# A change to a kernel

A Trainium2 kernel in raw Bass. Each change is traced through the code before it is run; then its result is given, and at the end why.

## The inputs

From the reference program:

~~~python
D_MODEL = 2048
BATCH = 1
SEQ = 512
DEPTH = 1
PLE_DIM = 256
D_CONV = D_MODEL // 2
CONV_K = 3
D_REC = D_MODEL // 2
HG_HEAD_DIM = 128
HG_HEADS = D_REC // HG_HEAD_DIM
HG_VDIM = D_REC // HG_HEADS
CHUNK = 64
EPS = 1e-6
LB_FLOOR = 1e-30
IN_SPLITS = [D_CONV, D_CONV, D_CONV, D_CONV,
             D_REC, D_REC, D_REC, D_REC,
             D_MODEL, D_MODEL]
IN_COLS = sum(IN_SPLITS)
ATTN_WIDTH = D_MODEL // 2
HEAD_DIM_ATTN = 128
N_HEADS_ATTN = ATTN_WIDTH // HEAD_DIM_ATTN
DILATION_PATTERNS = ((128, 1), (512, 4), (2048, 16))
RET_WIDTH = D_MODEL // 2
N_HEADS_RET = 4
RET_V_DIM = RET_WIDTH // N_HEADS_RET
RET_QK_DIM = RET_V_DIM // 2
RET_CHUNK = 128
MIX_WIDTH = ATTN_WIDTH + RET_WIDTH
IN_SPLIT_SIZES = (ATTN_WIDTH, ATTN_WIDTH, ATTN_WIDTH, ATTN_WIDTH,
                  N_HEADS_RET * RET_QK_DIM, N_HEADS_RET * RET_QK_DIM, RET_WIDTH, RET_WIDTH)
IN_PROJ_WIDTH = sum(IN_SPLIT_SIZES)
NORM_EPS = 1e-6
MASK_VALUE = -1e30
_drawn_inputs = setup_inputs
def setup_inputs(seed=0):
    out = dict(first_inputs(seed))
    for name, value in second_inputs(seed + 1).items():
        if name != "x":
            out[name + "_2"] = value
    return out
def setup_inputs(seed=0):
    import zlib
    import numpy as np
    out = dict(_drawn_inputs(seed))
    spreads = {}
    factors = {'norm_mix_g': 3.964,
     'hg_norm_g': 8.0,
     'ple_norm_g': 8.0,
     'final_norm_g': 2.703,
     'norm_gain_2': 8.0,
     'b_ada_2': 3.572,
     'final_gain_2': 2.844}
    for name, (base, spread) in spreads.items():
        noise = np.random.default_rng([zlib.crc32(name.encode()), seed]).standard_normal(out[name].shape)
        drawn = base * np.exp(spread * noise) if base else spread * noise
        out[name] = __import__('jax').numpy.asarray(drawn.astype(out[name].dtype))
    for name, factor in factors.items():
        out[name] = (out[name] * factor).astype(out[name].dtype)
    return out
~~~

## The kernel

This version passes the check below. Parts that the changes do not touch are left out, as marked.

~~~python
from collections import deque
import numpy as np
import concourse.bass as bass
from concourse import mybir
F32 = mybir.dt.float32
F32R = mybir.dt.float32r
F16 = mybir.dt.float16
U16 = mybir.dt.uint16
ALU = mybir.AluOpType
ACT = mybir.ActivationFunctionType
S = 512
D = 2048
EPS = 1e-6
LB_FLOOR = 1e-30
LN_SCALE = 1e15
TOEP = 896
LNEXP = "natural_log_exp_and_others"
SIG = "sigmoid_and_others"
NRAW, NSPL = 4, 3
AHEAD = 2
NDENSE = 6
SCALE = 128.0 ** -0.5
VEC = {}
# ... lines 24 to 28 left out
NVEC = _at
class Signal:
    def __init__(self, nc, name, by=1):
        self.sem, self.by, self.n, self.at = nc.alloc_semaphore(name), by, 0, {}
    def step(self, *events):
        self.n += self.by
        for e in events:
            assert e not in self.at, e
            self.at[e] = self.n
        return self.by
class Engine:
    def __init__(self, e):
        self.e, self.met, self.table = e, {}, None
    def wait_ge(self, signal, value):
        if self.met.get(signal, 0) < value:
            self.e.wait_ge(signal.sem, value)
            self.met[signal] = value
    def use(self, table):
        if table != self.table:
            self.e.preload_act_table_set(table)
            self.table = table
# ... lines 50 to 66 left out
def to_pause(part):
    answer = None
    while True:
        try:
            q = part.send(answer)
        except StopIteration:
            return False
        if q is None:
            return True
        answer = yield q
def idle(n):
    for _ in range(n):
        yield
class Turns:
    def __init__(self):
        self.chores, self.specials, self.pace, self.owed = deque(), deque(), 1.0, 0.0
    def piece(self, queue):
        while queue:
            if (yield from to_pause(queue[0])):
                return
            queue.popleft()
    def after_step(self):
        yield from self.piece(self.chores)
        self.owed += self.pace
        while self.owed >= 1:
            self.owed -= 1
            yield from self.piece(self.specials)
    def finish(self, queue):
        while queue:
            yield from self.piece(queue)
class Feed:
    def __init__(self, part):
        self.part, self.n = part, 0
    def upto(self, n):
        while self.n < n:
            self.n += 1
            yield from to_pause(self.part)
GROUPS = []
# ... lines 105 to 107 left out
    def add(name, w, row0, nk, col0):
        GROUPS.append((name, w, row0, nk, col0))
# ... lines 110 to 135 left out
NK = {name: nk for name, _, _, nk, _ in GROUPS}
FIRST = {}
UNITS = []
# ... lines 139 to 143 left out
KORDER = list(range(8, 16)) + list(range(8))
def hi_upto(n, k):
    return min(n + AHEAD if n or k else 0, len(UNITS) - 1) + 1
def lo_upto(n, k):
    return min(hi_upto(n, k), n + AHEAD + k % 2 if n else 3)
def load_upto(n, k):
    return min(lo_upto(n, k) + NRAW, len(UNITS))
def feed_upto(k, nk, ahead):
    return min((k if k < 2 else k - k % 2 + 1) + 1 + ahead, nk)
def build(nc, xT, pT, vec, logits, cst, masks, ident, w_in, w_a, w_b, w_o, w_gate, w_proj,
          w_ada, w_in2, w_out2, out):
    weights = {"w_in": w_in, "w_a": w_a, "w_b": w_b, "w_o": w_o, "w_gate": w_gate, "w_proj": w_proj,
               "w_in2": w_in2, "w_out2": w_out2}
    T, A, V, G, Y = (Engine(e) for e in (nc.tensor, nc.scalar, nc.vector, nc.gpsimd, nc.sync))
    base = 16512
    def sb(name, shape, dt, at):
        return nc.alloc_sbuf_tensor_at(name, [128] + shape, dt, offset=base + at)
    RAW = sb("RAW", [NRAW, 2, 512], F32, 0)
    WH = sb("WH", [NSPL, 2, 512], F32R, 16384)
    WL = sb("WL", [NSPL, 2, 512], F32R, 28672)
    XH = sb("XH", [16, 512], F32R, 40960)
    XL = sb("XL", [16, 512], F32R, 73728)
    C0 = 106496
    ONES = sb("ONES", [128], F32, C0)
    IDN = sb("IDN", [128], F32, C0 + 512)
    MASK = sb("MASK", [8, 128], U16, C0 + 1024)
    VV = sb("V", [NVEC], F32, C0 + 3072)
    MOD = sb("MOD", [48], F32, C0 + 3072 + 4 * NVEC)
    SM = sb("SM", [96], F32, C0 + 3264 + 4 * NVEC)
    LOGI = sb("LOGI", [8], F32, C0 + 3648 + 4 * NVEC)
    W0 = C0 + 3680 + 4 * NVEC
    def vcol(name, j):
        a, w = VEC[name]
        assert j < w
        return VV[:, a + j:a + j + 1]
    def vall(name):
        a, w = VEC[name]
        return VV[:, a:a + w]
    bank = [nc.alloc_psum_tensor(f"bank{i}", [128, 512], F32) for i in range(8)]
    dense = Signal(nc, "dense_matmuls")
    side = Signal(nc, "side_matmuls")
    hi = Signal(nc, "weights_hi")
    lo = Signal(nc, "weights_lo")
    xhi = Signal(nc, "operand_hi")
    xlo = Signal(nc, "operand_lo")
    ev_a = Signal(nc, "bank_read_by_act")
    ev_d = Signal(nc, "bank_read_by_dve")
    act = Signal(nc, "act_work")
    dve = Signal(nc, "dve_work")
    pool = Signal(nc, "pool_work")
    raw = [Signal(nc, f"raw{i}", 16) for i in range(NRAW)]
    ld = {name: Signal(nc, f"load_{name}", 16) for name in
          ("vec", "log", "idn", "msk", "x0", "x1", "x3", "x6", "x10", "xt0", "xt1", "xt2", "xt3", "p", "cst",
           "ada0", "ada1", "ada2", "x3_0", "x3_1", "x3_2", "x3_3")}
    stored = Signal(nc, "out_stored", 16)
    spilled = Signal(nc, "x3_spilled", 16)
    age = list(range(8))
    held = {b: None for b in range(8)}
    banks = {}
    shared = [False]
    def take(n, low, high):
        got = [b for b in age if shared[0] or low <= b < high][:n]
        for b in got:
            age.remove(b)
            age.append(b)
        return got
    def special_bank(key, by, event):
        b = take(1, NDENSE, 8)[0]
        banks[key] = b
        was, held[b] = held[b], (by, event)
        return bank[b], was
    def free_by(name):
        return ev_a if name[0] in ("iv", "cg", "ga", "gb", "proj", "gate", "qr", "kr", "vr", "qa", "ka", "va") else ev_d
    pe_turns, act_turns, dve_turns, sp_turns = Turns(), Turns(), Turns(), Turns()
    def pe_dense(name, xh, xl, ready, swap=False, kmap=None, fed=False, halves=False):
# ... lines 219 to 224 left out
        for k in range(nk):
# ... lines 226 to 231 left out
            for q, i in work:
                kk = kmap[q] if kmap else q
                b = mine[i]
                c = slice(i * 128, i * 128 + 128)
                if swap:
                    pairs = [(xh[:, kk, c], WH[:, s, q % 2]), (xl[:, kk, c], WH[:, s, q % 2]),
                             (xh[:, kk, c], WL[:, s, q % 2])]
                else:
                    pairs = [(WH[:, s, q % 2, c], xh[:, kk]), (WH[:, s, q % 2, c], xl[:, kk]),
                             (WL[:, s, q % 2, c], xh[:, kk])]
                for j, (l, r) in enumerate(pairs):
                    if j == 0:
                        T.wait_ge(hi, (yield hi, n))
                        T.wait_ge(xhi, (yield xhi, (ready, kk)))
                        T.wait_ge(xlo, (yield xlo, (ready, kk)))
                        if q == 0 and gone[i]:
                            T.wait_ge(gone[i][0], (yield gone[i]))
                    if j == 2:
                        T.wait_ge(lo, (yield lo, n))
                    first, final = q == 0 and j == 0, q == nk - 1 and j == 2
                    if halves:
                        nc.tensor.matmul(bank[b][:, 0:256], l, r[:, 0:256], start=first, stop=final,
                                         skip_group_check=True)
                        ins = nc.tensor.matmul(bank[b][:, 256:512], l, r[:, 256:512], start=False, stop=final,
                                               skip_group_check=True)
                    else:
                        ins = nc.tensor.matmul(bank[b][:, :], l, r, start=first, stop=final)
                    done = [(name, i)] * (j == 2 and q == nk - 1)
                    done += [("unit", n)] * (j == 2 and k % 2 == 1 and (q, i) == work[-1])
                    if done:
                        ins.then_inc(dense.sem, dense.step(*done))
            yield from pe_turns.after_step()
    made = {"hi": 0, "lo": 0, "load": 0}
    def act_dense(name, feed=None, ahead=2):
        for k in range(NK[name]):
            n = FIRST[name] + k // 2
            while made["hi"] < hi_upto(n, k):
                m = made["hi"]
                made["hi"] += 1
                A.wait_ge(raw[m % NRAW], (yield raw[m % NRAW], m))
                if m >= NSPL:
                    A.wait_ge(dense, (yield dense, ("unit", m - NSPL)))
                nc.scalar.copy(WH[:, m % NSPL], RAW[:, m % NRAW]).then_inc(hi.sem, hi.step(m))
            if feed:
                yield from feed.upto(feed_upto(k, NK[name], ahead))
            yield from act_turns.after_step()
    def dve_dense(name, feed=None, ahead=2):
        for k in range(NK[name]):
            n = FIRST[name] + k // 2
            while made["lo"] < lo_upto(n, k):
                m = made["lo"]
                made["lo"] += 1
                V.wait_ge(hi, (yield hi, m))
                if m >= NSPL:
                    V.wait_ge(dense, (yield dense, ("unit", m - NSPL)))
                nc.vector.tensor_tensor(WL[:, m % NSPL], RAW[:, m % NRAW], WH[:, m % NSPL].bitcast(F32),
                                        ALU.subtract).then_inc(lo.sem, lo.step(m))
            if feed:
                yield from feed.upto(feed_upto(k, NK[name], ahead))
            yield from dve_turns.after_step()
    def load_unit():
        m = made["load"]
        made["load"] += 1
        w, row, col = UNITS[m]
        if m >= NRAW:
            Y.wait_ge(lo, (yield lo, m - NRAW))
        nc.sync.dma_start(RAW[:, m % NRAW], weights[w][row:row + 256, col:col + 512]
                          .rearrange("(k p) n -> p k n", p=128)
                          ).then_inc(raw[m % NRAW].sem, raw[m % NRAW].step(m))
    def sp_dense(name):
        for k in range(NK[name]):
            n = FIRST[name] + k // 2
            while made["load"] < load_upto(n, k):
                yield from load_unit()
            yield from sp_turns.after_step()
    def ones_sum(out, src, event=None, start=True, stop=True):
        ins = nc.tensor.matmul(out[:, :], ONES[:, :], src, start=start, stop=stop)
        if event:
            ins.then_inc(side.sem, side.step(event))
    def rsqrt_act(key, m, y):
        A.wait_ge(dve, (yield dve, (key, "m")))
        A.use(LNEXP)
        nc.scalar.activation(y, m, ACT.Ln).then_inc(act.sem, act.step((key, "ln")))
        A.wait_ge(act, (yield act, (key, "ln")))
        nc.scalar.activation(y, y, ACT.Exp, scale=-0.5).then_inc(act.sem, act.step((key, "y")))
    def rsqrt_dve(key, scale, m, y, t, eps=EPS):
        V.wait_ge(side, (yield side, (key, "sum")))
        nc.vector.tensor_scalar(m, bank[banks[key]][:, :], scale, eps, ALU.mult, ALU.add
                                ).then_inc(dve.sem, dve.step((key, "m")))
        V.wait_ge(act, (yield act, (key, "y")))
        nc.vector.tensor_tensor(t, y, y, ALU.mult).then_inc(dve.sem, dve.step((key, "t0")))
        V.wait_ge(dve, (yield dve, (key, "t0")))
        nc.vector.scalar_tensor_tensor(out=t, in0=t, scalar=-0.5, in1=m, op0=ALU.mult, op1=ALU.mult
                                       ).then_inc(dve.sem, dve.step((key, "t")))
        V.wait_ge(dve, (yield dve, (key, "t")))
        nc.vector.scalar_tensor_tensor(out=y, in0=t, scalar=1.5, in1=y, op0=ALU.add, op1=ALU.mult
                                       ).then_inc(dve.sem, dve.step((key, "r")))
    X0 = sb("X0", [16, 512], F32, W0)
    XH1 = sb("XH1", [16, 512], F32R, W0 + 32768)
    XL1 = sb("XL1", [16, 512], F32R, W0 + 65536)
    R0 = sb("R0", [512], F32, W0 + 98304)
    SC = sb("SC", [5, 512], F32, 73728 + 11 * 2048)
    xv = xT.rearrange("(k p) s -> p k s", p=128)
    XLOADS = ([0], [1, 2], [3, 4, 5], [6, 7, 8, 9], [10, 11, 12, 13, 14, 15])
    xload = {k: ld[f"x{ks[0]}"] for ks in XLOADS for k in ks}
    LBV, T8, A8, L1P, OML = (SM[:, 8 * i:8 * i + 8] for i in range(5))
    NA8 = SM[:, 40:48]
    LF = sb("LF", [4, 512], F32, W0)
    KK = sb("KK", [4, 512], F32, W0 + 8192)
    Q = sb("Q", [4, 512], F32, W0 + 16384)
    VN = sb("VN", [4, 512], F32, W0 + 24576)
    O = sb("O", [8, 512], F32, W0 + 32768)
    YA = sb("YA", [8, 512], F32, W0 + 49152)
    CGB = sb("CGB", [4, 514], F32, W0 + 65536)
    RR = sb("RR", [512], F32, W0 + 73760)
    EE = sb("EE", [2, 512], F32, W0 + 75808)
    XX = sb("XX", [2, 512], F32, W0 + 79904)
    AT = sb("AT", [2560], F32, W0 + 84000)
    TMP = sb("TMP", [2, 512], F32, W0 + 92192)
    ATD = AT[:, :].rearrange("p (c x) -> p c x", x=640)[:, :, 0:128]
    CH = [slice(128 * c, 128 * c + 128) for c in range(4)]
    def feed_raw_act():
        A.wait_ge(ld["vec"], (yield ld["vec"], 0))
        for k in range(16):
            A.wait_ge(xload[k], (yield xload[k], 0))
            nc.scalar.activation(XH1[:, k], X0[:, k], ACT.Copy, scale=vcol("mix_g", k)
                                 ).then_inc(xhi.sem, xhi.step(("raw", k)))
            if k == 0:
                nc.scalar.activation(SC[:, 2], X0[:, k], ACT.Square).then_inc(act.sem, act.step(("sq0", k)))
            else:
                if k > 2:
                    A.wait_ge(pool, (yield pool, ("acc0", k - 2)))
                nc.scalar.activation(SC[:, k % 2], X0[:, k], ACT.Square).then_inc(act.sem, act.step(("sq0", k)))
            yield
    def feed_raw_dve():
        V.wait_ge(ld["vec"], (yield ld["vec"], 0))
        for k in range(16):
            V.wait_ge(xhi, (yield xhi, ("raw", k)))
            nc.vector.scalar_tensor_tensor(
                out=XL1[:, k], in0=X0[:, k], scalar=vcol("mix_g", k), in1=XH1[:, k].bitcast(F32),
                op0=ALU.mult, op1=ALU.subtract).then_inc(xlo.sem, xlo.step(("raw", k)))
            yield
    def feed_h_act():
        for k in range(16):
            A.wait_ge(dve, (yield dve, ("nrm", k)))
            nc.scalar.activation(XH[:, k], X0[:, k], ACT.Copy, scale=vcol("mix_g", k)
                                 ).then_inc(xhi.sem, xhi.step(("h", k)))
            yield
    def feed_h_dve():
        for k in range(17):
            if k < 16:
                V.wait_ge(dve, (yield dve, ("r0", "r")))
                V.wait_ge(xhi, (yield xhi, ("raw", k)))
                V.wait_ge(xlo, (yield xlo, ("raw", k)))
                nc.vector.tensor_tensor(X0[:, k], X0[:, k], R0[:, :], ALU.mult
                                        ).then_inc(dve.sem, dve.step(("nrm", k)))
# ... lines 388 to 396 left out
    def start_part(eng, bound, norm):
        for n in range(7):
            if eng in raw_feed:
                yield from raw_feed[eng].upto(min(16, 2 * n + 4))
            yield
        if bound:
            yield from bound
        yield
        yield
        yield from norm
        yield
        for n in range(1, 7):
            if eng in h_feed:
                yield from h_feed[eng].upto(n)
            yield
    def norm0_pe():
        b, was = special_bank("r0", dve, ("r0", "m"))
        T.wait_ge(pool, (yield pool, ("acc0", 15)))
        T.wait_ge(dve, (yield dve, "ones"))
        ones_sum(b, SC[:, 2], ("r0", "sum"))
    def bound_act():
        A.wait_ge(dve, (yield dve, "lb0"))
        A.use(LNEXP)
        nc.scalar.activation(T8, T8, ACT.Exp).then_inc(act.sem, act.step("lb_exp"))
        A.wait_ge(dve, (yield dve, "lb_oml"))
        nc.scalar.activation(L1P, OML, ACT.Ln).then_inc(act.sem, act.step("lb_l1p"))
        A.wait_ge(dve, (yield dve, "lb_scaled"))
        nc.scalar.activation(A8, T8, ACT.Ln).then_inc(act.sem, act.step("lb_ln"))
    def bound_dve():
        V.wait_ge(ld["vec"], (yield ld["vec"], 0))
        nc.vector.tensor_tensor(T8, vall("lb"), vall("lb"), ALU.subtract).then_inc(dve.sem, dve.step("lb0"))
        V.wait_ge(act, (yield act, "lb_exp"))
        nc.vector.reciprocal(A8, T8).then_inc(dve.sem, dve.step("lb1"))
        V.wait_ge(dve, (yield dve, "lb1"))
        nc.vector.tensor_tensor(T8, T8, A8, ALU.mult).then_inc(dve.sem, dve.step("lb2"))
        V.wait_ge(dve, (yield dve, "lb2"))
        nc.vector.tensor_tensor(LBV, T8, T8, ALU.subtract).then_inc(dve.sem, dve.step("lb3"))
        V.wait_ge(dve, (yield dve, "lb3"))
        nc.vector.tensor_scalar(LBV, LBV, 0.0, 1.0 - 1e-6, ALU.max, ALU.min).then_inc(dve.sem, dve.step("lb4"))
# ... lines 436 to 444 left out
    FT = [CGB[:, i, 2:514] for i in range(4)]
    FU = [EE[:, 0], EE[:, 1], XX[:, 0], XX[:, 1]]
    def forget_act(half):
# ... lines 448 to 462 left out
        else:
            A.wait_ge(pool, (yield pool, "pad"))
        for i in range(4):
            nc.scalar.activation(FT[i], LF[:, i], ACT.Abs).then_inc(act.sem, act.step(("f_abs", half, i)))
# ... lines 467 to 502 left out
    def forget_dve(half):
# ... lines 504 to 510 left out
        for i in range(4):
            V.wait_ge(dense, (yield dense, (("fl", half), i)))
            src = bank[banks["fl", half][i]][:, :]
            if half:
                nc.vector.tensor_copy(LF[:, i], src).then_inc(ev_d.sem, ev_d.step((("fl", half), i)))
            else:
                nc.vector.tensor_tensor(LF[:, i], src, R0[:, :], ALU.mult
# ... lines 518 to 527 left out
        for i in range(4):
            V.wait_ge(act, (yield act, ("f_ln", half, i)))
            nc.vector.scalar_tensor_tensor(out=FT[i], in0=LF[:, i], scalar=0.0, in1=FT[i], op0=ALU.min,
                                           op1=ALU.subtract).then_inc(dve.sem, dve.step(("f_ls", half, i)))
        V.wait_ge(act, (yield act, "lb_l1p"))
        for i in range(4):
# ... lines 534 to 542 left out
    def late(t, lev):
        h = 1 << (lev - 1)
        return t.rearrange("p (n x) -> p n x", x=2 * h)[:, :, h:]
# ... lines 546 to 598 left out
    def hgrn_act(i, hh):
# ... lines 600 to 615 left out
        for lev in range(1, 10):
            h = 1 << (lev - 1)
            E = EE[:, lev % 2]
            def vw(t):
                return t.rearrange("p (n x) -> p n x", x=2 * h)
# ... lines 621 to 653 left out
    def hgrn_dve(i, hh):
# ... lines 655 to 674 left out
        for lev in range(1, 10):
            h, u = 1 << (lev - 1), lev % 2
            E, X = EE[:, u], XX[:, u]
            n = S // (2 * h)
            def vw(t):
                return t.rearrange("p (n x) -> p n x", x=2 * h)
# ... lines 681 to 715 left out
    YH = sb("YH", [8, 512], F32R, W0)
    YL = sb("YL", [8, 512], F32R, W0 + 16384)
    M = sb("M", [16, 512], F32, W0 + 49152)
    SG = sb("SG", [4, 512], F32, W0 + 81920)
    AST = sb("AST", [3, 512], F32, W0 + 90112)
    ACC = sb("ACC", [2, 512], F32, W0 + 96256)
    CA = SM[:, 48:64]
# ... lines 723 to 739 left out
    def silu_act(name, tmp):
        for i in range(4):
            A.wait_ge(dense, (yield dense, (name, i)))
            if i > 1:
                A.wait_ge(dve, (yield dve, ("silu", name, i - 2)))
            elif name in tmp:
                A.wait_ge(dve, (yield dve, ("silu", tmp[name], i + 2)))
            A.use(SIG)
            nc.scalar.activation(TMP[:, i % 2], bank[banks[name][i]][:, :], ACT.Sigmoid
                                 ).then_inc(act.sem, act.step(("silu", name, i)))
    def silu_dve(name, dst, ready):
        for i in range(4):
            V.wait_ge(act, (yield act, ("silu", name, i)))
            nc.vector.tensor_tensor(TMP[:, i % 2], TMP[:, i % 2], bank[banks[name][i]][:, :], ALU.mult
                                    ).then_inc(ev_d.sem, ev_d.step((name, i)))
            V.wait_ge(ev_d, (yield ev_d, (name, i)))
            V.wait_ge(ready[i][0], (yield ready[i]))
            nc.vector.tensor_tensor(dst[i], dst[i], TMP[:, i % 2], ALU.mult
                                    ).then_inc(dve.sem, dve.step(("silu", name, i)))
    SILU_BEFORE = {("za", 1): ("za", 0), ("og", 0): ("za", 1), ("og", 1): ("og", 0)}
    def split_act(tag, dst, src, made_by, gone=None):
        for k in range(len(made_by)):
            A.wait_ge(made_by[k][0], (yield made_by[k]))
            if gone:
                A.wait_ge(gone[0], (yield gone))
            nc.scalar.copy(dst[:, k], src[:, k]).then_inc(xhi.sem, xhi.step((tag, k)))
            yield
    def split_dve(tag, dst, src, high, n):
        for k in range(n):
            V.wait_ge(xhi, (yield xhi, (tag, k)))
            nc.vector.tensor_tensor(dst[:, k], src[:, k], high[:, k].bitcast(F32), ALU.subtract
                                    ).then_inc(xlo.sem, xlo.step((tag, k)))
            yield
    YA_MADE = [(dve, ("silu", ("za", j // 4), j % 4)) for j in range(8)]
    O_MADE = [(dve, ("silu", ("og", j // 4), j % 4)) for j in range(8)]
    M_MADE = [(dve, ("m", j)) for j in range(16)]
    def ada_sp():
        for n in range(3):
            if n == 0:
                Y.wait_ge(xlo, (yield xlo, ("ya", 7)))
                Y.wait_ge(dve, (yield dve, ("silu", ("og", 1), 3)))
            load_ada(n)
        yield
        for n in range(192):
            if n + 3 < 192:
                Y.wait_ge(dve, (yield dve, ("ada", n)))
                load_ada(n + 3)
            yield
    def load_ada(n):
        c, k = divmod(n, 16)
        s = ld[f"ada{n % 3}"]
        nc.sync.dma_start(AST[:, n % 3], w_ada[k * 128:k * 128 + 128, 512 * c:512 * c + 512]
                          ).then_inc(s.sem, s.step(n))
    def ada_act():
        A.wait_ge(ld["vec"], (yield ld["vec"], 0))
        A.use(SIG)
        nc.scalar.activation(CA, vall("c"), ACT.Sigmoid).then_inc(act.sem, act.step("ca"))
        yield
        yield from idle(192)
# ... lines 799 to 839 left out
    XT = sb("XT", [16, 512], F32, W0 + 49152)
    X1 = sb("X1", [16, 512], F32, W0)
    PH = sb("PH", [2, 512], F32R, W0 + 32768)
    PL = sb("PL", [2, 512], F32R, W0 + 36864)
    PR = sb("PR", [2, 512], F32, W0 + 40960)
    AC = sb("AC", [2, 512], F32, W0 + 45056)
    GT = sb("GT", [4, 512], F32, W0 + 81920)
    NN = sb("NN", [4, 512], F32, W0 + 90112)
    SQ2 = sb("SQ2", [6, 512], F32, W0 + 32768)
    WG = sb("WG", [5, 128], F32, W0 + 49152)
    R1, R12 = NN[:, 1], NN[:, 3]
    GG = SM[:, 64:80]
    GF = SM[:, 48:64]
    x3_dram = nc.dram_tensor("x3_dram", [128, 16, 512], F32, kind="Internal").ap()
    def load_xt(i):
        Y.wait_ge(xlo, (yield xlo, ("m", 4 * i + 3)))
        nc.sync.dma_start(XT[:, 4 * i:4 * i + 4], xv[:, 4 * i:4 * i + 4]
                          ).then_inc(ld[f"xt{i}"].sem, ld[f"xt{i}"].step(0))
    def feed_g_act():
        for k in range(16):
            A.wait_ge(dve, (yield dve, ("gn", k)))
            A.wait_ge(dense, (yield dense, (("wo", 3), 3)))
            nc.scalar.activation(XH[:, k], GT[:, k % 4], ACT.Copy, scale=vcol("ple_g", k)
                                 ).then_inc(xhi.sem, xhi.step(("g", k)))
            yield
# ... lines 865 to 882 left out
    def feed_h2_act():
        A.wait_ge(dve, (yield dve, ("mod", 11)))
        for k in range(16):
            A.wait_ge(dve, (yield dve, ("h2n", k)))
            A.wait_ge(dense, (yield dense, (("gate", 3), 3)))
            nc.scalar.activation(XH[:, k], GT[:, k % 4], ACT.Identity, bias=MOD[:, k:k + 1]
                                 ).then_inc(xhi.sem, xhi.step(("h2", k)))
            yield
# ... lines 891 to 913 left out
    def rows_of(feed, n):
        for i in range(1, n + 1):
            yield from feed.upto(i)
            yield
    def spill_dve():
        V.wait_ge(dve, (yield dve, ("r_1", "r")))
        V.wait_ge(pool, (yield pool, ("acc2", 11)))
        for k in range(16):
            V.wait_ge(dve, (yield dve, ("h2n", min(k + 1, 15))))
            nc.vector.scalar_tensor_tensor(out=X1[:, k], in0=X1[:, k], scalar=vcol("fin_g", k), in1=R1,
                                           op0=ALU.mult, op1=ALU.mult).then_inc(dve.sem, dve.step(("x3", k)))
            yield
    def spill_sp():
        for k in range(16):
            if k % 4 == 3:
                Y.wait_ge(dve, (yield dve, ("x3", k)))
                nc.sync.dma_start(x3_dram[:, k - 3:k + 1], X1[:, k - 3:k + 1]
                                  ).then_inc(spilled.sem, spilled.step(k))
            yield
    YY = sb("Y", [16, 512], F32, W0 + 32768)
    V2 = sb("V2", [4, 1024], F32, W0)
    KB = sb("KB", [4, 512], F32, W0)
    VB = sb("VB", [4, 512], F32, W0 + 8192)
    KA0 = sb("KA0", [4, 512], F32, W0 + 16384)
    VA0 = sb("VA0", [4, 512], F32, W0 + 24576)
    PT = sb("PT", [4, 512], F32, W0 + 65536)
    PP = sb("PP", [2, 512], F32, W0 + 73728)
    TB = sb("TB", [TOEP], F32, W0 + 77824)
    TN = sb("TN", [4, 512], F32, W0 + 81408)
    CT = sb("CT", [2, TOEP], F16, W0 + 89600)
    CM = sb("CM", [3, TOEP], F16, W0 + 93184)
    LG = SM[:, 80:88]
    L8 = SM[:, 88:96]
    SS = sb("SS", [8], F32, W0 + 98560)
    TP = TN[:, 0:2].rearrange("p a b -> p (a b)")[:, 0:TOEP]
# ... lines 949 to 1036 left out
        def scores(i):
            b, was = special_bank(("as", h, i), dve, ("amax", h, i))
            T.wait_ge(was[0], (yield was))
            T.wait_ge(ev_a, (yield ev_a, (("qa", half), j)))
            T.wait_ge(ev_a, (yield ev_a, (("ka", half), j)))
            nc.tensor.matmul(b[:, :], YY[:, h, 128 * i:128 * i + 128], K[:, j], start=True, stop=True
                             ).then_inc(side.sem, side.step(("as", h, i)))
# ... lines 1044 to 1073 left out
        def soft(i):
            st = SS[:, 4 * (i % 2):4 * (i % 2) + 4]
            A.wait_ge(dve, (yield dve, ("aneg", h, i)))
            A.use(LNEXP)
            nc.scalar.activation(PP[:, i % 2], PP[:, i % 2], ACT.Exp, bias=st[:, 1:2]
                                 ).then_inc(act.sem, act.step(("aexp", h, i)))
# ... lines 1080 to 1104 left out
    def attention_dve(h, left):
        sl = -float(2.0 ** -(h + 1))
        def soft(i):
# ... lines 1108 to 1118 left out
            nc.vector.tensor_scalar(st[:, 1:2], st[:, 0:1], -1.0, None, ALU.mult
                                    ).then_inc(dve.sem, dve.step(("aneg", h, i)))
        V.wait_ge(ld["cst"], (yield ld["cst"], 0))
        if h == 0:
            V.wait_ge(dve, (yield dve, ("rp", 3, 3)))
# ... lines 1124 to 1150 left out
    TZ = sb("TZ", [4, 512], F32, W0 + 81408)
# ... lines 1152 to 1156 left out
    ZNEXT = {8: 12, 12: 0, 0: 4}
    ZBASE = (8, 12, 0, 4)
    def y_made(k):
        return (dve, ("y", k)) if k >= 8 else (act, ("ay", k))
    def z_rest_dve(zb):
        for i in range(4):
            V.wait_ge(act, (yield act, ("zsig", zb + i)))
            V.wait_ge(ev_d, (yield ev_d, (("z", zb), i)))
            nc.vector.tensor_tensor(YY[:, zb + i], YY[:, zb + i], TZ[:, i], ALU.mult
                                    ).then_inc(dve.sem, dve.step(("gated", zb + i)))
            yield
    def feed_y_act():
        for k in KORDER:
            A.wait_ge(dve, (yield dve, ("gated", k)))
            A.wait_ge(dense, (yield dense, ("unit", FIRST["z", 4] + k // 2)))
            nc.scalar.copy(XH[:, k], YY[:, k]).then_inc(xhi.sem, xhi.step(("y", k)))
            yield
    def feed_y_dve():
        for k in KORDER:
            V.wait_ge(xhi, (yield xhi, ("y", k)))
            nc.vector.tensor_tensor(XL[:, k], YY[:, k], XH[:, k].bitcast(F32), ALU.subtract
                                    ).then_inc(xlo.sem, xlo.step(("y", k)))
            yield
    y_feed = {"act": Feed(feed_y_act()), "dve": Feed(feed_y_dve())}
    def pe():
# ... lines 1182 to 1217 left out
        for g in range(4):
            yield from pe_dense(("proj", g), PH, PL, "p")
            if g == 0:
                b, was = special_bank("r_ple", dve, ("r_ple", "m"))
                T.wait_ge(was[0], (yield was))
                T.wait_ge(pool, (yield pool, ("acc1", 11)))
                ones_sum(b, AC[:, 0], None, stop=False)
                for i in range(4):
# ... lines 1226 to 1232 left out
        T.wait_ge(was2[0], (yield was2))
        T.wait_ge(pool, (yield pool, ("acc2", 11)))
        T.wait_ge(dve, (yield dve, "wg"))
        ones_sum(b2, AC[:, 1], None, stop=False)
# ... lines 1237 to 1271 left out
        for g in range(4):
            yield from pe_dense(("out", g), XH, XL, "y", kmap=KORDER, fed=True)
        b, was = special_bank("r_out", dve, ("r_out", "m"))
        T.wait_ge(was[0], (yield was))
        T.wait_ge(pool, (yield pool, ("acc3", 11)))
        ones_sum(b, A2[:, :], None, stop=False)
        for i in range(4):
            T.wait_ge(act, (yield act, ("sq3", 12 + i)))
            ones_sum(b, G2[:, i], ("r_out", "sum") if i == 3 else None, start=False, stop=i == 3)
    def act_program():
        turns = act_turns
        A.use(LNEXP)
        for name, dst, src in (("vec", VV[:, :], vec), ("log", LOGI[:, :], logits.partition_broadcast(128)),
                               ("idn", IDN[:, :], ident),
                               ("msk", MASK[:, :, :], masks.rearrange("p (l t) -> p l t", l=8))):
            nc.scalar.dma_start(dst, src).then_inc(ld[name].sem, ld[name].step(0))
        turns.specials.append(start_part("act", bound_act(), rsqrt_act("r0", SC[:, 3], R0[:, :])))
        yield from act_dense(("fl", 0), raw_feed["act"])
        yield from turns.finish(turns.specials)
        for half in range(2):
            if half:
                yield from act_dense(("fl", 1))
                yield from turns.finish(turns.specials)
            work = forget_act(half)
            yield from to_pause(work)
            turns.chores.append(work)
            yield from act_dense(("q", half), None if half else h_feed["act"])
            yield from turns.finish(turns.chores)
# ... lines 1300 to 1364 left out
        for g in range(4):
            yield from act_dense(("wo", g), None if g else m_feed)
            if g == 0:
                A.wait_ge(ld["p"], (yield ld["p"], 0))
                A.wait_ge(xlo, (yield xlo, ("o", 7)))
                A.wait_ge(dense, (yield dense, (("wb", 3), 3)))
                for k in range(2):
                    nc.scalar.copy(PH[:, k], PR[:, k]).then_inc(xhi.sem, xhi.step(("p", k)))
            for i in range(4):
                j = 4 * g + i
# ... lines 1375 to 1378 left out
                else:
                    dst = GT[:, i]
                    if j > 4:
                        A.wait_ge(pool, (yield pool, ("acc1", j - 4)))
                    else:
                        A.wait_ge(dve, (yield dve, ("m", 15)))
                nc.scalar.activation(dst, X1[:, j], ACT.Square).then_inc(act.sem, act.step(("sq1", j)))
        for g in range(4):
            yield from act_dense(("proj", g))
# ... lines 1388 to 1396 left out
        for g in range(4):
            yield from act_dense(("gate", g), g_feed["act"])
            for i in range(4):
                A.wait_ge(dense, (yield dense, (("gate", g), i)))
                if g:
                    A.wait_ge(dve, (yield dve, ("x2", 4 * g - 4 + i)))
                else:
                    A.wait_ge(xlo, (yield xlo, ("g", 12 + i)))
# ... lines 1405 to 1407 left out
            for i in range(4):
                j = 4 * g + i
                A.wait_ge(dve, (yield dve, ("x2", j)))
                if g == 3:
                    A.wait_ge(dense, (yield dense, (("proj", 3), 3)))
# ... lines 1413 to 1415 left out
                for u in range(2):
# ... lines 1417 to 1420 left out
                    else:
                        A.wait_ge(dense, (yield dense, (("proj", 3), 3)))
                        if j > 1:
                            A.wait_ge(pool, (yield pool, ("acc2u", u, j - 1)))
                        dst = SQ2[:, u]
                    nc.scalar.activation(dst, X1[:, j], ACT.Square, scale=scale
# ... lines 1427 to 1439 left out
        for i in range(4):
            A.wait_ge(dense, (yield dense, (("kr", 0), i)))
            nc.scalar.activation(YY[:, 9 + 2 * i], bank[banks["kr", 0][i]][:, :], ACT.Copy, scale=SCALE
                                 ).then_inc(ev_a.sem, ev_a.step((("kr", 0), i)))
        A.wait_ge(ld["log"], (yield ld["log"], 0))
        nc.scalar.activation(L8, LOGI[:, :], ACT.Abs).then_inc(act.sem, act.step("lg0"))
        A.wait_ge(act, (yield act, "lg0"))
        A.use(LNEXP)
# ... lines 1448 to 1515 left out
                                         ).then_inc(act.sem, act.step(("x4", j)))
        yield from rsqrt_act("r_out", N2[:, 0], N2[:, 1])
    def first_norm_act():
        yield from idle(4)
        yield from rsqrt_act("r_1", NN[:, 0], R1)
    def first_norm_dve():
        yield from idle(4)
        V.wait_ge(dve, (yield dve, ("r_12", "r")))
        yield from rsqrt_dve("r_1", 1.0 / D, NN[:, 0], R1, NN[:, 2])
    def dve_program():
# ... lines 1526 to 1606 left out
        for g in range(4):
# ... lines 1608 to 1613 left out
            for i in range(4):
                j = 4 * g + i
                V.wait_ge(dense, (yield dense, (("wo", g), i)))
                V.wait_ge(ld[f"xt{g}"], (yield ld[f"xt{g}"], 0))
                nc.vector.tensor_tensor(X1[:, j], XT[:, j], bank[banks["wo", g][i]][:, :], ALU.add
                                        ).then_inc(ev_d.sem, ev_d.step((("wo", g), i)))
# ... lines 1620 to 1624 left out
        for g in range(4):
            yield from dve_dense(("gate", g), g_feed["dve"])
            for i in range(4):
# ... lines 1628 to 1634 left out
                nc.vector.tensor_tensor(X1[:, j], X1[:, j], GT[:, i], ALU.add
                                        ).then_inc(dve.sem, dve.step(("x2", j)))
            if g == 2:
                nc.vector.tensor_scalar(WG[:, 4], ONES[:, :], EPS, None, ALU.mult
# ... lines 1639 to 1693 left out
        for g in range(4):
            yield from dve_dense(("out", g), y_feed["dve"])
            for i in range(4):
                j = 4 * g + i
                V.wait_ge(dense, (yield dense, (("out", g), i)))
                V.wait_ge(ld[f"x3_{g}"], (yield ld[f"x3_{g}"], 0))
                nc.vector.scalar_tensor_tensor(
                    out=X3[:, j], in0=bank[banks["out", g][i]][:, :], scalar=MOD[:, 32 + j:33 + j], in1=X3[:, j],
# ... lines 1702 to 1704 left out
        for k in range(16):
            if k < 12 and k % 3 != 2:
                V.wait_ge(act, (yield act, ("x4", k)))
                nc.vector.tensor_tensor(X3[:, k], X3[:, k], N2[:, 1], ALU.mult
                                        ).then_inc(dve.sem, dve.step(("out", k)))
# ... lines 1710 to 1714 left out
    def pool_program():
        for k in range(1, 16):
            G.wait_ge(act, (yield act, ("sq0", k)))
            if k > 1:
                G.wait_ge(pool, (yield pool, ("acc0", k - 1)))
            nc.gpsimd.tensor_tensor(SC[:, 2], SC[:, 2], SC[:, k % 2], ALU.add
                                    ).then_inc(pool.sem, pool.step(("acc0", k)))
        G.wait_ge(dense, (yield dense, (("fl", 0), 3)))
        nc.gpsimd.memset(AT[:, 0:2048], 0.0).then_inc(pool.sem, pool.step("at0"))
        nc.gpsimd.memset(CGB[:, :, 0:2], 0.0).then_inc(pool.sem, pool.step("pad"))
        for hh in range(8):
            if hh:
                G.wait_ge(act, (yield act, ("low", hh - 1, 9)))
            nc.gpsimd.memset(RR[:, :], 0.0).then_inc(pool.sem, pool.step(("r", hh)))
        for j in range(1, 12):
            G.wait_ge(act, (yield act, ("sq1", j)))
            if j > 1:
                G.wait_ge(pool, (yield pool, ("acc1", j - 1)))
            nc.gpsimd.tensor_tensor(AC[:, 0], AC[:, 0], GT[:, j % 4], ALU.add
                                    ).then_inc(pool.sem, pool.step(("acc1", j)))
        for j in range(1, 12):
            for u in range(2):
                G.wait_ge(act, (yield act, ("sq2u", u, j)))
                if j > 1:
                    G.wait_ge(pool, (yield pool, ("acc2u", u, j - 1)))
                nc.gpsimd.tensor_tensor(AC[:, u], AC[:, u], SQ2[:, u], ALU.add
                                        ).then_inc(pool.sem, pool.step(("acc2u", u, j),
                                                                       *([("acc2", j)] if u else [])))
        G.wait_ge(spilled, (yield spilled, 15))
        G.wait_ge(xlo, (yield xlo, ("h2", 15)))
        nc.gpsimd.dma_start(CT[:, :, :], cst[:, 0:2 * TOEP].rearrange("p (a b) -> p a b", a=2)
                            ).then_inc(ld["cst"].sem, ld["cst"].step("first"))
        nc.gpsimd.dma_start(CM[:, :, :], cst[:, 2 * TOEP:].rearrange("p (a b) -> p a b", a=3)
                            ).then_inc(ld["cst"].sem, ld["cst"].step(0))
        for j in range(1, 12):
            G.wait_ge(act, (yield act, ("sq3", j)))
            if j > 1:
                G.wait_ge(pool, (yield pool, ("acc3", j - 1)))
            nc.gpsimd.tensor_tensor(A2[:, :], A2[:, :], G2[:, j % 4], ALU.add
                                    ).then_inc(pool.sem, pool.step(("acc3", j)))
        G.wait_ge(dve, (yield dve, ("r_out", "r")))
        for k in range(2, 12, 3):
            G.wait_ge(act, (yield act, ("x4", k)))
            nc.gpsimd.tensor_tensor(X3[:, k], X3[:, k], N2[:, 1], ALU.mult
                                    ).then_inc(pool.sem, pool.step(("out", k)))
    def sp():
        turns = sp_turns
        def load_x(ks):
            s = ld[f"x{ks[0]}"]
            nc.sync.dma_start(X0[:, ks[0]:ks[-1] + 1], xv[:, ks[0]:ks[-1] + 1]).then_inc(s.sem, s.step(0))
        load_x(XLOADS[0])
        for n in range(NRAW):
            yield from load_unit()
            load_x(XLOADS[1 + n])
        for half in range(2):
            for name in ("fl", "q", "iv", "cg", "xa", "bg", "za"):
                yield from sp_dense((name, half))
        yield from sp_dense(("og", 0))
        yield from sp_dense(("og", 1))
        turns.specials.append(idle(8))
        for g in range(4):
            yield from sp_dense(("ga", g))
            if g == 0:
                turns.specials.append(ada_sp())
                turns.pace = 1.2
            yield from sp_dense(("wa", g))
        for g in range(4):
# ... lines 1782 to 1789 left out
        def load_rest():
            yield from idle(5)
            yield from load_xt(2)
            yield from idle(4)
            yield from load_xt(3)
# ... lines 1795 to 1798 left out
        nc.sync.dma_start(PR[:, :, :], pT.rearrange("(k p) s -> p k s", p=128)
                          ).then_inc(ld["p"].sem, ld["p"].step(0))
        for g in range(1, 4):
            yield from sp_dense(("wo", g))
# ... lines 1803 to 1815 left out
        for i in range(4):
            nc.sync.dma_start(X3[:, 4 * i:4 * i + 4], x3_dram[:, 4 * i:4 * i + 4]
                              ).then_inc(ld[f"x3_{i}"].sem, ld[f"x3_{i}"].step(0))
        for g in range(4):
            yield from sp_dense(("out", g))
# ... lines 1821 to 1830 left out
def constants():
    d = np.arange(TOEP)[None, :] - 384 - np.arange(128)[:, None]
    n = abs(d)
    count = (n <= 64).astype(int) + ((n <= 256) & (n % 4 == 0)) + ((n <= 1024) & (n % 16 == 0))
    cst = np.concatenate([np.maximum(d, 0), np.maximum(-d, 0), d >= 0, d <= 0, count], 1).astype(np.float16)
    s, t = np.arange(128)[:, None], np.arange(128)[None, :]
    masks = [s == t]
    for lev in range(1, 8):
        h = 1 << (lev - 1)
        masks.append((s // (2 * h) == t // (2 * h)) & (s % (2 * h) < h) & (t % (2 * h) >= h))
    return cst, np.concatenate(masks, 1).astype(np.uint16), np.eye(128, dtype=np.float32)
def kernel(**inputs):
# ... lines 1843 to 1845 left out
    def cols(v):
        return np.ascontiguousarray(v.reshape(-1, 128).T)
    vec = np.concatenate([cols(i[n]) for n in (
        "norm_mix_g", "conv_w", "lb_param", "hg_norm_g", "ple_norm_g", "final_norm_g", "c_2",
        "norm_gain_2", "b_ada_2", "final_gain_2")], 1)
    logits = np.concatenate([i["ret_decay_logit_f_2"].reshape(1, 4), i["ret_decay_logit_b_2"].reshape(1, 4)], 1)
    cst, masks, ident = constants()
# ... lines 1853 to 1861 left out
    args = {k[3:]: nc.dram_tensor(k, v.shape, mybir.dt.from_np(v.dtype), kind="ExternalInput").ap()
            for k, v in arrays.items()}
    out = nc.dram_tensor("out", (D, S), F32, kind="ExternalOutput").ap()
# ... lines 1865 to 1868 left out
~~~

## The check

Each version is built for the chip and then run in the instruction-level simulator with its race detector on. The run must end, and the outputs must be finite and agree with the reference within bounds. A version can fail by a data race, a semaphore race, a deadlock, NaN or inf, wrong values, a read of memory that it has not written, or a refusal by the build. The simulator fills memory that was never written with NaN and refuses most reads of bytes that still belong to an earlier tile.

## Change 1, to the kernel above

~~~diff
--- before.py
+++ after.py
@@ -193,7 +193,7 @@
     pool = Signal(nc, "pool_work")
     raw = [Signal(nc, f"raw{i}", 16) for i in range(NRAW)]
     ld = {name: Signal(nc, f"load_{name}", 16) for name in
-          ("vec", "log", "idn", "msk", "x0", "x1", "x3", "x6", "x10", "xt0", "xt1", "xt2", "xt3", "p", "cst",
+          ("vec", "log", "idn", "msk", "x0", "x1", "x2", "x4", "x7", "x11", "xt0", "xt1", "xt2", "xt3", "p", "cst",
            "ada0", "ada1", "ada2", "x3_0", "x3_1", "x3_2", "x3_3")}
     stored = Signal(nc, "out_stored", 16)
     spilled = Signal(nc, "x3_spilled", 16)
@@ -241,13 +241,13 @@
                              (WL[:, s, q % 2, c], xh[:, kk])]
                 for j, (l, r) in enumerate(pairs):
                     if j == 0:
-                        T.wait_ge(hi, (yield hi, n))
+                        T.wait_ge(hi, (yield hi, n if n or q else "first"))
                         T.wait_ge(xhi, (yield xhi, (ready, kk)))
                         T.wait_ge(xlo, (yield xlo, (ready, kk)))
                         if q == 0 and gone[i]:
                             T.wait_ge(gone[i][0], (yield gone[i]))
                     if j == 2:
-                        T.wait_ge(lo, (yield lo, n))
+                        T.wait_ge(lo, (yield lo, n if n or q else "first"))
                     first, final = q == 0 and j == 0, q == nk - 1 and j == 2
                     if halves:
                         nc.tensor.matmul(bank[b][:, 0:256], l, r[:, 0:256], start=first, stop=final,
@@ -268,6 +268,13 @@
             while made["hi"] < hi_upto(n, k):
                 m = made["hi"]
                 made["hi"] += 1
+                if m == 0:
+                    yield from feed.upto(1)
+                    A.wait_ge(raw[0], (yield raw[0], "first"))
+                    nc.scalar.copy(WH[:, 0, 0], RAW[:, 0, 0]).then_inc(hi.sem, hi.step("first"))
+                    A.wait_ge(raw[0], (yield raw[0], 0))
+                    nc.scalar.copy(WH[:, 0, 1], RAW[:, 0, 1]).then_inc(hi.sem, hi.step(0))
+                    continue
                 A.wait_ge(raw[m % NRAW], (yield raw[m % NRAW], m))
                 if m >= NSPL:
                     A.wait_ge(dense, (yield dense, ("unit", m - NSPL)))
@@ -281,6 +288,13 @@
             while made["lo"] < lo_upto(n, k):
                 m = made["lo"]
                 made["lo"] += 1
+                if m == 0:
+                    yield from feed.upto(1)
+                    for k2, event in ((0, "first"), (1, 0)):
+                        V.wait_ge(hi, (yield hi, event))
+                        nc.vector.tensor_tensor(WL[:, 0, k2], RAW[:, 0, k2], WH[:, 0, k2].bitcast(F32), ALU.subtract
+                                                ).then_inc(lo.sem, lo.step(event))
+                    continue
                 V.wait_ge(hi, (yield hi, m))
                 if m >= NSPL:
                     V.wait_ge(dense, (yield dense, ("unit", m - NSPL)))
@@ -332,7 +346,7 @@
     R0 = sb("R0", [512], F32, W0 + 98304)
     SC = sb("SC", [5, 512], F32, 73728 + 11 * 2048)
     xv = xT.rearrange("(k p) s -> p k s", p=128)
-    XLOADS = ([0], [1, 2], [3, 4, 5], [6, 7, 8, 9], [10, 11, 12, 13, 14, 15])
+    XLOADS = ([0], [1], [2, 3], [4, 5, 6], [7, 8, 9, 10], [11, 12, 13, 14, 15])
     xload = {k: ld[f"x{ks[0]}"] for ks in XLOADS for k in ks}
     LBV, T8, A8, L1P, OML = (SM[:, 8 * i:8 * i + 8] for i in range(5))
     NA8 = SM[:, 40:48]
@@ -356,12 +370,19 @@
             A.wait_ge(xload[k], (yield xload[k], 0))
             nc.scalar.activation(XH1[:, k], X0[:, k], ACT.Copy, scale=vcol("mix_g", k)
                                  ).then_inc(xhi.sem, xhi.step(("raw", k)))
-            if k == 0:
-                nc.scalar.activation(SC[:, 2], X0[:, k], ACT.Square).then_inc(act.sem, act.step(("sq0", k)))
-            else:
-                if k > 2:
-                    A.wait_ge(pool, (yield pool, ("acc0", k - 2)))
-                nc.scalar.activation(SC[:, k % 2], X0[:, k], ACT.Square).then_inc(act.sem, act.step(("sq0", k)))
+            for j in range(k - 1 if k else 16, 16 if k == 15 else k):
+                if j > 2:
+                    A.wait_ge(pool, (yield pool, ("acc0", j - 2)))
+                nc.scalar.activation(SC[:, j % 2 if j else 2], X0[:, j], ACT.Square
+                                     ).then_inc(act.sem, act.step(("sq0", j)))
+            if k == 8:
+                nc.scalar.dma_start(MASK[:, :, :], masks.rearrange("p (l t) -> p l t", l=8)
+                                    ).then_inc(ld["msk"].sem, ld["msk"].step(0))
+            if k == 9:
+                nc.scalar.dma_start(IDN[:, :], ident).then_inc(ld["idn"].sem, ld["idn"].step(0))
+            if k == 10:
+                nc.scalar.dma_start(LOGI[:, :], logits.partition_broadcast(128)
+                                    ).then_inc(ld["log"].sem, ld["log"].step(0))
             yield
     def feed_raw_dve():
         V.wait_ge(ld["vec"], (yield ld["vec"], 0))
@@ -1281,10 +1302,7 @@
     def act_program():
         turns = act_turns
         A.use(LNEXP)
-        for name, dst, src in (("vec", VV[:, :], vec), ("log", LOGI[:, :], logits.partition_broadcast(128)),
-                               ("idn", IDN[:, :], ident),
-                               ("msk", MASK[:, :, :], masks.rearrange("p (l t) -> p l t", l=8))):
-            nc.scalar.dma_start(dst, src).then_inc(ld[name].sem, ld[name].step(0))
+        nc.scalar.dma_start(VV[:, :], vec).then_inc(ld["vec"].sem, ld["vec"].step(0))
         turns.specials.append(start_part("act", bound_act(), rsqrt_act("r0", SC[:, 3], R0[:, :])))
         yield from act_dense(("fl", 0), raw_feed["act"])
         yield from turns.finish(turns.specials)
@@ -1762,10 +1780,19 @@
         def load_x(ks):
             s = ld[f"x{ks[0]}"]
             nc.sync.dma_start(X0[:, ks[0]:ks[-1] + 1], xv[:, ks[0]:ks[-1] + 1]).then_inc(s.sem, s.step(0))
+        def load_half(k, event):
+            w, row, col = UNITS[0]
+            nc.sync.dma_start(RAW[:, 0, k], weights[w][row + 128 * k:row + 128 * k + 128, col:col + 512]
+                              ).then_inc(raw[0].sem, raw[0].step(event))
         load_x(XLOADS[0])
-        for n in range(NRAW):
+        load_half(0, "first")
+        load_x(XLOADS[1])
+        load_half(1, 0)
+        made["load"] = 1
+        for n in range(1, NRAW):
             yield from load_unit()
             load_x(XLOADS[1 + n])
+        load_x(XLOADS[5])
         for half in range(2):
             for name in ("fl", "q", "iv", "cg", "xa", "bg", "za"):
                 yield from sp_dense((name, half))
~~~

### Trace

1. The hunks, in order.
- `ld` names: x2, x4, x7, x11 replace x3, x6, x10, so there is one more load semaphore.
- `pe_dense`: the waits on `hi` and `lo` take the event `"first"` when n and q are both 0.
- `act_dense`: unit 0 is copied to `WH[:, 0]` in two halves, after `feed.upto(1)`, with waits on `raw[0]` for `"first"` and 0.
- `dve_dense`: unit 0 is subtracted into `WL[:, 0]` in two halves.
- `XLOADS`: six lists instead of five.
- `feed_raw_act`: the squares lag one row, and the loads of MASK, IDN and LOGI move to k = 8, 9, 10.
- `act_program`: only `vec` is loaded at the start.
- `sp`: unit 0 is loaded by two DMAs through `load_half`, then units 1 to 3, then the last x list.

2. Names and lists. The keys of `XLOADS` are x0, x1, x2, x4, x7, x11. All six stand in `ld`, and the lists cover 0 to 15 once each. `load_x(XLOADS[0])`, `load_x(XLOADS[1])`, then n = 1, 2, 3 give lists 2, 3, 4, then `load_x(XLOADS[5])`. Every x semaphore gets exactly one DMA, and `xload` waits for 16. This closes.

3. PE waits. n is 0 only for q = 0 and 1, the two rows of unit 0. At q = 0 the expression `n if n or q else "first"` gives `"first"`, and at q = 1 it gives 0. The `hi` signal steps `"first"` to 1 and 0 to 2, then unit 1 to 3. The matmul at q = 0 reads `WH[:, 0, 0]` and `WL[:, 0, 0]`, which are the halves written before those steps. For q = 1, values of 2 cover `WH[:, 0, 1]` and `WL[:, 0, 1]`. `hi` and `lo` are raised by compute instructions, ScalarE and VectorE, one per instruction, so their order is that of the engine's queue. This closes.

4. Could the early `feed.upto(1)` stall ACT or DVE? On ACT, `hi_upto(0, 0)` is min(0, ...) + 1 = 1, so m = 0 comes first. The feed waits for `vec` and x0, writes `XH1[:, 0]`, and for k = 0 the range `range(16, 0)` is empty, so no square is issued. Both DMAs are issued without waits: `vec` by ACT just before, and x0 by SP first. The DVE feed waits for `xhi` ("raw", 0), which that ACT instruction raises. The dve call for ("fl", 0) is left out; its feed argument is not printed. No cycle appears in the printed lines.

5. Squares. At k = 1 the range is 0..0, so j = 0 writes `SC[:, 2]`. At k = 2, j = 1 writes `SC[:, 1]`. At k = 8, j = 7 waits for ("acc0", 5) and writes `SC[:, 1]`, the slot that accumulation 5 read. At k = 15 the range is 14..15, so j = 14 waits for acc0 12 and j = 15 for acc0 13. Events ("sq0", 0) to ("sq0", 15) each step once. The Pool loop reads `SC[:, 2]` after ("sq0", 1), a later ACT step than ("sq0", 0). X0 rows are overwritten by `("nrm", k)` only after `("r0", "r")`. That follows acc0 15, which needs every square. This closes.

6. Late ACT loads. MASK, IDN and LOGI lie in their own places at C0 and are not shared with a work area. Each DMA keeps its own semaphore. The printed reader of LOGI waits `ld["log"]`. The readers of IDN and MASK are in omitted lines and cannot be traced.

7. The split load of unit 0. `load_half(0, "first")` issues a DMA of `RAW[:, 0, 0]` with `.then_inc(raw[0].sem, raw[0].step("first"))`, which sets the event at 16. Then comes `load_x(XLOADS[1])`, then `load_half(1, 0)`, which sets event 0 at 32. Shapes agree: 128 partitions by 512 floats on both sides, rows 0..127 and 128..255.

SP has no wait between the two. So both DMAs may be in flight on the semaphore `raw[0]` together.

8. What does ACT wait for? `A.wait_ge(raw[0], (yield raw[0], "first"))` is a wait for 16. Is the value 16 reached only when the first half has landed? The Trainium skill's page on DMA says a DMA's 16 counts are posted by SDMA engines that finish independently, and that with two DMAs in flight on one semaphore a threshold can be met by the later one's early completions.

Here each half spans 128 partitions, so k is 16. Suppose eight engines finish both halves and the other eight finish neither. The count is 8 × 2 = 16. The wait passes while the partitions served by the other eight engines have no first-half data in `RAW[:, 0, 0]`.

9. Does something else order them? Ring order on each engine puts the first half's write before the second half's increment on that same engine, but nothing orders the sixteen engines against each other. The x1 DMA between the halves has its own semaphore and no wait. The waits in `feed.upto(1)`, for `vec` and x0, concern other DMAs and say nothing of `raw[0]`. So the wait for 16 can be satisfied by increments of either DMA. The suspicion holds.

10. Consequence. `nc.scalar.copy(WH[:, 0, 0], RAW[:, 0, 0])` may read bytes that the DMA is still writing, and the DVE subtract follows `hi` "first" and inherits that. The second wait, for 32, is sound because both DMAs must be complete.

A comparison with other double steps: `ld["cst"]` also takes two DMAs, but its printed wait is for event 0, the total of 32. `spilled` takes four and is waited on at event 15, the total of 64. Reloads of `raw[m % NRAW]` come only after `lo` of unit m − 4, which follows the earlier load. The new wait for a partial total is of another kind.

11. Reload of slot 0. Unit 4 waits `lo` for event 0, value 2, so both halves of RAW slot 0 have been read by ACT and DVE before it is overwritten. `raw[0]` then goes to 48. `made["load"] = 1` makes `load_unit` start at unit 1. This closes.

12. Weighing. The loop order, the event names and the lagged squares close in the printed lines. The fault is the wait for 16 on `raw[0]` while two unordered DMAs of 16 each are outstanding. It exists on every schedule, since SP issues the halves with no wait between. The data race on `RAW[:, 0, 0]` is its consequence, so the ambiguous wait should be met first. A pass would need the two DMAs of one queue to be held as completing in order, which the skill denies. The forecast is a semaphore race.

Verdict before the run: it fails with a semaphore race (chance of passing: 13 in 100).

### Result

The version failed with a semaphore race.

~~~text
SemaphoreRace: Activation (I-131) waits for semaphore $111 raw0 >= 16, which can be met by SP (I-118) (incremented it to 16) and also by SP (I-120) (incremented it to 32): on hardware the wait may pass after either.
~~~

## Trying a fix

Steps 7 to 9 found this: Activation (I-131) is the ACT wait for raw0 >= 16, and SP (I-118) and SP (I-120) are the two `load_half` DMAs counting to 16 and 32. The first half needs a semaphore of its own.

~~~diff
--- before.py
+++ after.py
@@ -195,5 +195,5 @@
     ld = {name: Signal(nc, f"load_{name}", 16) for name in
           ("vec", "log", "idn", "msk", "x0", "x1", "x2", "x4", "x7", "x11", "xt0", "xt1", "xt2", "xt3", "p", "cst",
-           "ada0", "ada1", "ada2", "x3_0", "x3_1", "x3_2", "x3_3")}
+           "ada0", "ada1", "ada2", "x3_0", "x3_1", "x3_2", "x3_3", "w0")}
     stored = Signal(nc, "out_stored", 16)
     spilled = Signal(nc, "x3_spilled", 16)
@@ -271,5 +271,5 @@
                 if m == 0:
                     yield from feed.upto(1)
-                    A.wait_ge(raw[0], (yield raw[0], "first"))
+                    A.wait_ge(ld["w0"], (yield ld["w0"], 0))
                     nc.scalar.copy(WH[:, 0, 0], RAW[:, 0, 0]).then_inc(hi.sem, hi.step("first"))
                     A.wait_ge(raw[0], (yield raw[0], 0))
@@ -1781,12 +1781,12 @@
             s = ld[f"x{ks[0]}"]
             nc.sync.dma_start(X0[:, ks[0]:ks[-1] + 1], xv[:, ks[0]:ks[-1] + 1]).then_inc(s.sem, s.step(0))
-        def load_half(k, event):
+        def load_half(k, s):
             w, row, col = UNITS[0]
             nc.sync.dma_start(RAW[:, 0, k], weights[w][row + 128 * k:row + 128 * k + 128, col:col + 512]
-                              ).then_inc(raw[0].sem, raw[0].step(event))
+                              ).then_inc(s.sem, s.step(0))
         load_x(XLOADS[0])
-        load_half(0, "first")
+        load_half(0, ld["w0"])
         load_x(XLOADS[1])
-        load_half(1, 0)
+        load_half(1, raw[0])
         made["load"] = 1
         for n in range(1, NRAW):
~~~

`ld["w0"]` counts only the first half, and `raw[0]` counts the second half to 16, then unit 4 to 32 after `lo` event 0, which follows ACT's waits for both halves. Each wait thus meets one DMA only. One more semaphore is taken; the number in the message leaves room below 256. The remaining risk lies in readers of MASK and IDN in left-out lines, whose loads moved, and it looks small. Chance of passing: 90 in 100.

The patched version passed the check.

The run confirms that the patched version has no ambiguous wait the check reports and that its outputs agree; it was not run on a chip. The patch cures the fault: the wait before the first copy now counts one DMA. It adds no wait and keeps both loads free to overlap, at the price of one semaphore. The printed `cst` and `spilled` waits use full totals, so neither needs mending.

## Why change 1 failed

The deciding rule is on the Trainium skill's DMA page: a DMA's count is the sum of posts from engines that finish independently, so a partial total over two DMAs in flight does not show that the first has landed. Before the change unit 0 was one DMA, with one wait for its full count.

A chip would be exposed too: the skill reports stale partitions measured on trn2 from this sharing. Here the copy of `RAW[:, 0, 0]` could take stale bytes into `WH` (not run).

The trace in hindsight. Steps 7 to 9 decided it, and their conclusion holds. Step 9 gives one wrong reason: ring order does not put an earlier write before a later one. The second half's increment comes after the first half's write on the same engine because the increment is a strongly ordered write. The counts 16, 32, then 48 after unit 4 recompute correctly. Step 12's "It exists on every schedule" holds for the ambiguous wait; the stale read itself is only possible.

Step 4 rested on the left-out call for ("fl", 0) on DVE, and step 6 on left-out readers of IDN and MASK. The patched version keeps those parts, the halved waits of step 3 and the lagged squares of step 5 unchanged and passes, so the check raises nothing against them; on the chip they remain unsettled by a run. The data race that the trace named was the same fault's consequence, not a second fault.

To carry over. When one DMA is split in two so that a consumer can start on the first part, check whether both parts raise one semaphore with no wait between them: only the full total is then a sound wait, and a partial one needs its own semaphore.
